# A change to a kernel

A Trainium2 kernel in Tile. Each change is traced through the code before it is run; then its result is given, and at the end why.

## The inputs

From the reference program:

~~~python
D_MODEL = 1024
BATCH = 1
SEQ = 256
DEPTH = 2
D_MIX = D_MODEL
HEAD_DIM = 64
A_HEADS = 6
A_DIM = A_HEADS * HEAD_DIM
IDX_HEADS = 4
IDX_DIM = 64
TOPK_MAX = 256
Q_BLOCK = 128
B_HEADS = 6
B_DK = 64
B_DV = 64
B_DIM = B_HEADS * B_DV
HGRN_CHUNK = 64
C_GROUPS = 4
C_DIM = D_MIX - A_DIM - B_DIM
C_GROUP_DIM = C_DIM // C_GROUPS
C_CHUNK = 128
ROPE_THETA = 10000.0
F_DENSE = 2816
N_EXPERTS = 8
TOP_K = 2
F_EXPERT = 3584
N_DENSE = (DEPTH + 1) // 2
N_MOE = DEPTH // 2
EPS = 1e-6
IN_WIDTHS = (A_DIM, HEAD_DIM, HEAD_DIM, IDX_HEADS * IDX_DIM, IDX_DIM, IDX_HEADS, B_HEADS * B_DK, B_HEADS * B_DK, B_HEADS * B_DV, B_HEADS * B_DV, 2 * C_DIM)
IN_DIM = sum(IN_WIDTHS)
N_MEM = 256
SC_WIDTH = D_MODEL // 2
SC_GROUPS = 8
CONV_K = 3
POOL_WIDTH = D_MODEL // 2
POOL_WINDOWS = (2, 4, 8, 16)
POOL_GROUP = POOL_WIDTH // len(POOL_WINDOWS)
EVEN_IN = 3 * SC_WIDTH + POOL_WIDTH
EVEN_MIX = SC_WIDTH + POOL_WIDTH
ML_HEADS = 4
ML_HEAD_DIM = 128
ML_WIDTH = ML_HEADS * ML_HEAD_DIM
def setup_inputs(seed=0):
    out = dict(first_inputs(seed))
    for name, value in second_inputs(seed + 1).items():
        if name != "x":
            out[name + "_2"] = value
    return out
def setup_inputs(seed=0):
    import zlib
    import numpy as np
    out = dict(_drawn_inputs(seed))
    spreads = {}
    factors = {'hgrn_out_norm': 4.284,
     'gmlp_vnorm_g': 5.027,
     'gmlp_vnorm_b': 3.792,
     'gmlp_b_s': 6.053,
     'norm_xattn_g_2': 8.0,
     'mem_norm_g_2': 5.849,
     'od_q_norm_g_2': 8.0,
     'od_kv_norm_g_2': 8.0,
     'od_ml_norm_g_2': 3.313}
    for name, (base, spread) in spreads.items():
        noise = np.random.default_rng([zlib.crc32(name.encode()), seed]).standard_normal(out[name].shape)
        drawn = base * np.exp(spread * noise) if base else spread * noise
        out[name] = __import__('jax').numpy.asarray(drawn.astype(out[name].dtype))
    for name, factor in factors.items():
        out[name] = (out[name] * factor).astype(out[name].dtype)
    return out
~~~

## The kernel

This version passes the check below. Parts that the changes do not touch are left out, as marked.

~~~python
import math
from contextlib import ExitStack
import concourse.bass as bass
import concourse.tile as tile
from concourse import mybir
from concourse.masks import make_identity
F32 = mybir.dt.float32
F32R = mybir.dt.float32r
I32 = mybir.dt.int32
U32 = mybir.dt.uint32
AF = mybir.ActivationFunctionType
OP = mybir.AluOpType
AX = mybir.AxisListType
P = 128
D = 1024
T = 256
EPS = 1e-6
NEG = -1.0e38
REPL = -3.0e38
BIG = -1.0e30
class Body:
    def __init__(self, ctx, tc, a, out):
        self.ctx, self.tc, self.nc, self.a, self.out = ctx, tc, tc.nc, a, out
        self.n = 0
        self.dbg = {}
    def pool(self, name, bufs=1, psum=False, ctx=None):
        kw = dict(space=bass.MemoryType.PSUM) if psum else {}
        return (ctx or self.ctx).enter_context(self.tc.tile_pool(name=name, bufs=bufs, **kw))
    def t(self, pool, shape, tag, dtype=F32, bufs=None):
        self.n += 1
        kw = {} if bufs is None else dict(bufs=bufs)
        return pool.tile(list(shape), dtype, name=f"{tag}_{self.n}", tag=tag, **kw)
    def c(self, shape, tag, dtype=F32):
        return self.t(self.cst, shape, tag, dtype)
    def acc(self, n=512):
        return self.t(self.psA, [P, 512], "acc")[:, :n]
    def ps(self):
        return self.t(self.psT, [P, 512], "ps")
    def dump(self, name, xs):
        if name in self.dbg:
            for b in range(2):
                self.nc.sync.dma_start(self.dbg[name][:, b, :], xs[b])
    def raw_tile(self, W, kt0, nkt, n0, n):
        key = (W.tensor.name, W.offset, kt0, nkt, n0, n)
        if key in self.early:
            return self.early.pop(key)
        r = self.raw([P, nkt, n])
        self.nc.sync.dma_start(r, W[kt0 * P:(kt0 + nkt) * P, n0:n0 + n].rearrange("(k p) n -> p k n", p=P))
        return r
    def raw(self, shape, dtype=F32):
        pools = self.rawps
        self.nraw += 1
        return self.t(pools[self.nraw % len(pools)], shape, "raw", dtype)
    def fetch(self, W, kt0, nkt, n0, n):
        r = self.raw_tile(W, kt0, nkt, n0, n)
        self.early[(W.tensor.name, W.offset, kt0, nkt, n0, n)] = r
    def wsplit(self, r, nkt, n):
        nc = self.nc
        step = max(1, 1024 // n)
        parts = []
        for k0 in range(0, nkt, step):
            m = min(step, nkt - k0)
            wh = self.t(self.whp, [P, m, n], "wh", F32R)
            wl = self.t(self.wlp, [P, m, n], "wl", F32R)
            nc.scalar.activation(wh, r[:, k0:k0 + m, :], AF.Copy)
            nc.vector.tensor_tensor(wl, r[:, k0:k0 + m, :], wh.bitcast(F32), op=OP.subtract)
            parts.append((wh, wl))
        return lambda k: tuple(w[:, k % step, :] for w in parts[k // step])
    def wtile(self, W, kt0, nkt, n0, n):
        return self.wsplit(self.raw_tile(W, kt0, nkt, n0, n), nkt, n)
    def mm3(self, ac, hi, lo, wh, wl, first, last):
        nc = self.nc
        nc.tensor.matmul(ac, hi, wh, start=first, stop=False)
        nc.tensor.matmul(ac, hi, wl, start=False, stop=False)
        nc.tensor.matmul(ac, lo, wh, start=False, stop=last)
    def g_lin_a(self, acts, W, kts, n0, n, accs, done=None, kstep=None):
        kstep = kstep or max(1, min(kts, 2048 // n))
        for k0 in range(0, kts, kstep):
            nk = min(kstep, kts - k0)
            wt = self.wtile(W, k0, nk, n0, n)
            for i, ac in enumerate(accs):
                for k in range(nk):
                    self.mm3(ac, *acts(i, k0 + k), *wt(k), k0 + k == 0, k0 + k == kts - 1)
            yield
        if done:
            done(accs)
    def lin_a(self, *a, **k):
        for _ in self.g_lin_a(*a, **k):
            pass
    def g_lin_b(self, hh, hl, W, kts, n0, nft, cb):
        nc = self.nc
        per = max(1, min(2, 2048 // (kts * P)))
        for f0 in range(0, nft, per):
            nf = min(per, nft - f0)
            acc = self.acc()
            wt = self.wtile(W, 0, kts, n0 + f0 * P, nf * P)
            for f in range(nf):
                ac = acc[:, f * T:(f + 1) * T]
                for k in range(kts):
                    lh, ll = (w[:, f * P:(f + 1) * P] for w in wt(k))
                    nc.tensor.matmul(ac, lh, hh[:, k, :], start=k == 0, stop=False)
                    nc.tensor.matmul(ac, lh, hl[:, k, :], start=False, stop=False)
                    nc.tensor.matmul(ac, ll, hh[:, k, :], start=False, stop=k == kts - 1)
            for f in range(nf):
                cb(f0 + f, acc[:, f * T:(f + 1) * T])
            yield
    def lin_b(self, *a):
        for _ in self.g_lin_b(*a):
            pass
    def down(self, acts, W, kts, nb, done, tail=1, hook=None, order=None):
        accs = [[self.acc() for _ in range(2)] for _ in range(nb)]
        starts = list(order or range(0, kts, 2))
        begin, end = starts[0], starts[-1] + 1
        head, rest = starts[:-tail], starts[-tail:]
        def mms(b, k, w):
            hi, lo = acts(b, k)
            for h in range(2):
                sl = slice(h * 512, (h + 1) * 512)
                self.mm3(accs[b][h], hi, lo, w[0][:, sl], w[1][:, sl], k == begin, k == end)
        for k0 in head:
            wt = self.wtile(W, k0, 2, 0, D)
            for k in range(2):
                for b in range(nb):
                    mms(b, k0 + k, wt(k))
            if hook:
                hook(k0)
        wts = [(k0, self.wtile(W, k0, 2, 0, D)) for k0 in rest]
        for b in range(nb):
            for k0, wt in wts:
                for k in range(2):
                    mms(b, k0 + k, wt(k))
        for b in range(nb):
            done(b, accs[b])
    def weave(self, *gens):
        live = [(g, n) for g, n in gens]
        while live:
            for item in list(live):
                g, n = item
                for _ in range(n):
                    if next(g, self) is self:
                        live.remove(item)
                        break
    def transpose(self, out, in_, m):
        self.nc.tensor.transpose(out, in_, self.ident[:m, :m])
    def split(self, src, hi, lo):
        self.nc.scalar.activation(hi, src, AF.Copy)
        self.nc.vector.tensor_tensor(lo, src, hi.bitcast(F32), op=OP.subtract)
    def to_T(self, src, n, hi, lo):
        for g in range(0, n, 4):
            m = min(4, n - g)
            pt = self.ps()
            for q in range(m):
                self.transpose(pt[:, q * P:(q + 1) * P], src[:, (g + q) * P:(g + q + 1) * P], P)
            v = pt[:, :m * P].rearrange("p (a b) -> p a b", b=P)
            self.split(v, hi[:, g:g + m, :], lo[:, g:g + m, :])
    def rpow(self, ss, n, scale, pool, tag):
        nc = self.nc
        ms = self.t(pool, [P, n], tag + "_m", bufs=2)
        nc.gpsimd.tensor_scalar(ms, ss, scale, EPS, op0=OP.mult, op1=OP.add)
        r = self.t(pool, [P, n], tag + "_r", bufs=2)
        nc.gpsimd.tensor_tensor(r, ms, self.mhalf.to_broadcast([P, n]), op=OP.pow)
        return r
    def rstd(self, x, d):
        nc = self.nc
# ... lines 165 to 173 left out
        nc.gpsimd.tensor_tensor(r, ms, self.mhalf, op=OP.pow)
        return r
    def diag(self, rs):
        dg = self.t(self.sm, [P, P], "dg", bufs=2)
        self.nc.vector.tensor_scalar(dg, self.ident, rs, None, op0=OP.mult)
        return dg
    def norm_block(self, x, n, put, rs=None):
        nc = self.nc
        rs = self.rstd(x, n * P) if rs is None else rs
        dg = self.diag(rs)
        for g in range(0, n, 4):
            m = min(4, n - g)
            pt = self.ps()
            for q in range(m):
                nc.tensor.matmul(pt[:, q * P:(q + 1) * P], x[:, (g + q) * P:(g + q + 1) * P], dg, start=True, stop=True)
            put(g, pt[:, :m * P].rearrange("p (a b) -> p a b", b=P))
        return rs
    def norm_T(self, xs, gcol, shcol=None, full=None, n=8, pools=None, tags=("hTh", "hTl"), known=(None, None)):
        nc = self.nc
# ... lines 193 to 195 left out
        for b, x in enumerate(xs):
            def put(g, pv, b=b):
                m = pv.shape[1]
                t32 = None
                if shcol is not None and full is None:
                    t32 = self.t(self.sm, [P, 4, P], "junk", bufs=2)
                for q in range(m):
# ... lines 203 to 205 left out
                    if full is not None:
                        if k % 2:
                            nc.vector.tensor_scalar(full[:, k, tk], v, gc, shcol[:, k:k + 1], op0=OP.mult, op1=OP.add)
                        else:
                            nc.scalar.activation(full[:, k, tk], v, AF.Identity, scale=gc, bias=shcol[:, k:k + 1])
                    elif shcol is None:
                        nc.scalar.activation(hh[:, k, tk], v, AF.Copy, scale=gc)
                        nc.vector.scalar_tensor_tensor(hl[:, k, tk], v, gc, hh[:, k, tk].bitcast(F32), op0=OP.mult, op1=OP.subtract)
                    else:
                        nc.scalar.activation(t32[:, q, :], v, AF.Identity, scale=gc, bias=shcol[:, k:k + 1])
                if t32 is not None:
# ... lines 217 to 220 left out
        if full is not None:
            return rss
        return hh, hl
    def tok(self, hh, hl):
        return lambda i, kt: (hh[:, kt, i * P:(i + 1) * P], hl[:, kt, i * P:(i + 1) * P])
    def resid(self, b, accs, gb=None):
        nc = self.nc
        for h, acc in enumerate(accs):
            xs = self.x[b][:, h * 512:(h + 1) * 512]
            if gb is None:
                nc.vector.tensor_tensor(xs, xs, acc, op=OP.add)
            else:
                tmp = self.t(self.sm, [P, 512], "junk", bufs=2)
                nc.vector.tensor_tensor(tmp, acc, gb[:, h * 512:(h + 1) * 512], op=OP.mult)
                nc.vector.tensor_tensor(xs, xs, tmp, op=OP.add)
    def bcast(self, pool, ap1d, n, tag):
        r = self.t(pool, [P, n], tag)
        self.nc.sync.dma_start(r, ap1d.partition_broadcast(P))
        return r
    def columns(self, tag, items):
        nc = self.nc
        rows = sum(n for _, _, n in items)
        with ExitStack() as ctx:
            r = self.t(self.pool("rows" + tag, 1, ctx=ctx), [rows, P], "rows")
            o = 0
# ... lines 246 to 256 left out
    def setup(self):
# ... lines 258 to 261 left out
        self.rawps = [self.pool("raw", 4)] * 4
        self.whp = self.pool("wh", 4)
        self.wlp = self.pool("wl", 4)
        self.psA = self.pool("psA", 4, psum=True)
        self.psT = self.pool("psT", 4, psum=True)
        self.early, self.nraw, self.cols = {}, 0, {}
        self.rows = lambda ap, s: ap.rearrange(s, p=P)
        self.ident = self.c([P, P], "ident")
# ... lines 270 to 281 left out
    def load_x(self):
        self.x = []
        for b in range(2):
            x = self.t(self.io, [P, D], f"x{b}")
            self.nc.sync.dma_start(x, self.a["x"][0, b * P:(b + 1) * P, :])
            self.x.append(x)
    def constants_a(self):
        nc, a = self.nc, self.a
        rows = self.rows
        self.columns("colsA", [
            ("g_mix", rows(a["g_norm_mix"], "l (t p) -> (l t) p"), 16),
            ("g_ffn", rows(a["g_norm_ffn"], "l (t p) -> (l t) p"), 16),
            ("lb", rows(a["hgrn_lb_logits"], "l (t p) -> (l t) p"), 6),
            ("b_s", a["gmlp_b_s"].rearrange("l g t -> (l g) t"), 8),
        ])
    def tables(self):
        nc, a = self.nc, self.a
        tctx = ExitStack()
        self.tmp = self.pool("tmp", 1, ctx=tctx)
        inv = self.bcast(self.tmp, a["rope_inv"][0], 48, "inv")
        self.rope = {}
        for tag, key, o, h in (("A", "positions", 0, 32), ("B", "positions_2", 32, 16)):
            pi = self.t(self.tmp, [P, 2], "pi" + tag, I32)
            nc.scalar.dma_start(pi, a[key][0].rearrange("(b p) -> p b", p=P))
            pf = self.t(self.tmp, [P, 2], "pf" + tag)
            nc.vector.tensor_copy(pf, pi)
# ... lines 308 to 350 left out
        for _ in range(4):
# ... lines 352 to 360 left out
    def g_ada(self, l, j, out):
        nc, a = self.nc, self.a
        ap, bufs, abufs = self.adap
# ... lines 364 to 373 left out
        if j in (2, 5):
            for h in range(2):
# ... lines 376 to 378 left out
                nc.scalar.activation(out[:, sl], pt, AF.Copy)
        else:
            pt = self.ps()
            for q in range(8):
                nc.tensor.matmul(pt[:, q:q + 1], ac[:, q * P:(q + 1) * P], self.one, start=True, stop=True)
            nc.vector.tensor_copy(out, pt[:, :8])
    def g_ada_norm(self, l, j):
        nc = self.nc
        sh = self.c([P, 8], f"sh{l}{j}")
        sc = self.c([P, 8], f"sc{l}{j}")
        gs = self.c([P, 8], f"gs{l}{j}")
        yield from self.g_ada(l, j + 1, sc)
        g = self.cols["g_ffn" if j else "g_mix"][:, l * 8:l * 8 + 8]
        nc.vector.scalar_tensor_tensor(gs, sc, 1.0, g, op0=OP.add, op1=OP.mult)
        yield from self.g_ada(l, j, sh)
        self.mod[l, j] = (sh, gs)
    def g_ada_gate(self, l, j):
        gb = self.t(self.gates[j], [P, D], f"gb{j}")
        yield from self.g_ada(l, j, gb)
        self.mod[l, j] = gb
    def side_step(self):
        while self.side:
            if next(self.side[0], self) is not self:
                return
            self.side.pop(0)
    def side_flush(self):
        while self.side:
            self.side_step()
    def rope_apply(self, src, dst, cs, sn, nh, h, pool, tag):
        nc = self.nc
        b2 = lambda ap, w: ap[:, None, :].to_broadcast([P, nh, w])
        t2 = self.t(pool, [P, nh, 2 * h], tag)
        nc.vector.tensor_tensor(t2[:, :, :h], src[:, :, h:], b2(sn[:, :h], h), op=OP.mult)
        nc.vector.tensor_tensor(t2[:, :, h:], src[:, :, :h], b2(sn[:, h:], h), op=OP.mult)
        nc.vector.tensor_tensor(dst, src, b2(cs, 2 * h), op=OP.mult)
        nc.vector.tensor_tensor(dst, dst, t2, op=OP.add)
    def g_attend(self, pool, j, nh, dv, logits, scale, bias, v, tag, res, halves=1, pb=1):
        nc = self.nc
        nb = j + 1
        S = nb * P
# ... lines 419 to 438 left out
        def finish(grp, pT):
            for q, (h, s) in enumerate(grp):
                nc.tensor.matmul(o[:, h * dv:(h + 1) * dv], pT[:, q, :], v(h, s), start=s == 0, stop=s == nb - 1)
# ... lines 442 to 456 left out
    def scaled(self, pool, o, rs, nh, dv, tag, bufs=None):
        r = self.t(pool, [P, nh, dv], tag, bufs=bufs)
        self.nc.vector.tensor_tensor(r, o[:, :nh * dv].rearrange("p (h d) -> p h d", d=dv),
                                     rs[:, :, None].to_broadcast([P, nh, dv]), op=OP.mult)
        return r.rearrange("p h d -> p (h d)")
    def g_dsa(self, pool, st):
        nc = self.nc
# ... lines 464 to 499 left out
    def g_dsa_block(self, pool, j, st):
# ... lines 501 to 504 left out
        S = (j + 1) * P
        score = self.t(pool, [P, T], "dsc", bufs=2)
        pts = []
        for h in range(4):
# ... lines 509 to 513 left out
            if h == 0:
                nc.vector.tensor_scalar(score[:, :S], v, 0.0, iw[:, j, 0:1], op0=OP.max, op1=OP.mult)
            else:
                rl = self.t(pool, [P, T], "drl", bufs=2)
                nc.scalar.activation(rl[:, :S], v, AF.Relu)
# ... lines 519 to 534 left out
        def logits(h, ps, j=j, S=S):
            bp = 64 * (h % 2)
            nc.tensor.matmul(ps, qkT[bp:bp + 64, h // 2, j * P:(j + 1) * P], qkT[bp:bp + 64, 3, :S], start=True, stop=True)
# ... lines 538 to 545 left out
    def lbounds(self):
        nc = self.nc
        lb = self.cols["lb"]
        d = self.c([P, 6], "lbd")
        nc.vector.tensor_tensor(d[:, 0:3], lb[:, 3:6], lb[:, 0:3], op=OP.subtract)
        nc.vector.tensor_scalar(d[:, 3:6], d[:, 0:3], -1.0, None, op0=OP.mult)
        return self.logsig(d, [P, 6], self.cst, "lbls")
    def logsig(self, f, shape, pool, tag, etag=None):
        nc = self.nc
        e = self.t(pool, shape, etag or tag + "e", bufs=3 if etag else None)
        nc.scalar.activation(e, f, AF.Abs)
        nc.scalar.activation(e, e, AF.Exp, scale=-1.0)
        nc.scalar.activation(e, e, AF.Ln, bias=self.one[:shape[0]])
        o = self.t(pool, shape, tag + "o")
        nc.vector.scalar_tensor_tensor(o, f, 0.0, e, op0=OP.min, op1=OP.subtract)
        return o
    def g_hgrn(self, pool, l, st):
        nc = self.nc
# ... lines 564 to 569 left out
        LB = self.t(pool, shp, "hLB")
# ... lines 571 to 573 left out
        else:
            b3 = lambda ap: ap[:, :, None].to_broadcast(shp)
            lbc = self.lbounds()
            A, C = b3(lbc[:, 0:3]), b3(lbc[:, 3:6])
# ... lines 578 to 592 left out
        B = self.t(pool, shp, "hf")
# ... lines 594 to 599 left out
        at = self.t(pool, [P, 12, 64], "hat")
        def products(src_s, src_t, job, level=0):
            for q in range(2):
                pt = self.ps()
                rw = slice(64 * q, 64 * q + 64)
                for c in range(6):
                    b, f = c // 3, c % 3
                    for u in range(1 if level == 6 else 2):
                        s0 = b * P + 64 * u
                        t0 = s0 + 64 if level == 6 else s0
                        nc.tensor.matmul(pt[64 * u:64 * u + 64, c * 64:(c + 1) * 64], src_s[rw, f, s0:s0 + 64], src_t[rw, f, t0:t0 + 64], start=True, stop=True)
                job(q * 6, pt[:, :384].rearrange("p (a b) -> p a b", b=64))
        def factors(j):
            L = 1 << j
            v = lambda ap: ap.rearrange("p f (n w) -> p (f n) w", w=2 * L)
            M = self.t(pool, shp, "hM", bufs=3)
            mid = v(B)[:, :, L - 1:L].to_broadcast([P, 3 * T // (2 * L), L])
            nc.vector.tensor_tensor(v(M)[:, :, :L], v(LB)[:, :, :L], mid, op=OP.add)
            if j < 7:
                nc.vector.tensor_tensor(v(M)[:, :, L:], v(B)[:, :, L:], mid, op=OP.subtract)
                nc.scalar.activation(fl(M), fl(M), AF.Exp)
            else:
                nc.scalar.activation(v(M)[:, :, :L], v(M)[:, :, :L], AF.Exp)
                nc.scalar.activation(v(M)[:, :, L:], v(B)[:, :, L:], AF.Exp)
            nc.vector.tensor_tensor(v(M)[:, :, L:], v(M)[:, :, L:], v(qT)[:, :, L:], op=OP.mult)
            return M
        while not st.get("fq"):
            yield
        idb = self.id64[:, None, :].to_broadcast([P, 6, 64])
        M = factors(0)
# ... lines 630 to 632 left out
        for j in range(8):
            cur = M
            if j < 7:
                M = factors(j + 1)
# ... lines 637 to 639 left out
            elif j == 6:
                x2 = self.t(pool, [P, 12, 64], "hLB")
                products(cur, cur, lambda c0, pv: nc.scalar.activation(x2[:64, c0:c0 + 6, :], pv[:64], AF.Copy), 6)
                nc.scalar.activation(x2[64:, :, :], at[64:, :, :], AF.Copy)
            else:
                a01 = self.t(pool, [P, 6, P], "hlso")
                for q in range(2):
# ... lines 647 to 669 left out
    def headnorm(self, pool, o, nh, d, tag, sqtag, otag, bufs=2):
        nc = self.nc
        sq = self.t(pool, [P, nh * d], sqtag, bufs=bufs)
        nc.scalar.activation(sq, o[:, :nh * d], AF.Square)
        ss = self.t(pool, [P, nh], tag + "ss", bufs=2)
        nc.vector.tensor_reduce(ss, sq.rearrange("p (h d) -> p h d", d=d), AX.X, OP.add)
        rs = self.rpow(ss, nh, 1.0 / d, pool, tag)
        return self.scaled(pool, o, rs, nh, d, otag, bufs)
    def g_gmlp(self, pool, l, st):
        nc, a = self.nc, self.a
# ... lines 680 to 720 left out
    def mixer_a(self, l, side):
        nc, a = self.nc, self.a
        sh1, gs1 = self.mod[l, 0]
        W = a["w_in"][l]
        hh, hl = self.norm_T(self.x, gs1, sh1)
        with ExitStack() as ctx:
            pool = self.pool(f"mixA{l}", 1, ctx=ctx)
            acts = self.tok(hh, hl)
# ... lines 729 to 760 left out
            def sides():
                for g in side:
                    yield from g
            with ExitStack() as dctx:
                dp = self.pool(f"dsa{l}", 1, ctx=dctx)
                gp = self.pool(f"gmlp{l}", 1, ctx=dctx)
                self.weave((stream(), 1), (self.g_dsa(dp, st), 3), (self.g_dsa_block(dp, 1, st), 2), (self.g_dsa_block(dp, 0, st), 2), (self.g_hgrn(pool, l, st), 1), (self.g_gmlp(gp, l, st), 1), (sides(), 1))
            g1 = self.mod[l, 2]
            self.down(self.tok(st["mh"], st["ml"]), a["w_out"][l], 8, 2, lambda b, ac: self.resid(b, ac, g1), order=(6, 0, 2, 4))
    def ffn(self, hh, hl, Wg, g0, Wu, u0, F, Wd, done):
        nc = self.nc
        with ExitStack() as ctx:
            pool = self.pool(f"ffn{self.n}", 1, ctx=ctx)
            acts = self.tok(hh, hl)
            aT = []
            pend = None
            def turn(s, th, tl, m):
                for b in range(2):
                    self.to_T(s[b], m, th[:, :, b * P:(b + 1) * P], tl[:, :, b * P:(b + 1) * P])
            for f0 in range(0, F, 512):
                n = min(512, F - f0)
                m = n // P
                ag = [self.acc(n) for _ in range(2)]
                for _ in self.g_lin_a(acts, Wg, 8, g0 + f0, n, ag, kstep=4):
                    self.side_step()
                if pend:
# ... lines 787 to 790 left out
                au = [self.acc(n) for _ in range(2)]
                for _ in self.g_lin_a(acts, Wu, 8, u0 + f0, n, au, kstep=4):
                    self.side_step()
                th = self.t(pool, [P, m, T], "fth", F32R, bufs=6)
# ... lines 795 to 799 left out
            def fa(i, kt):
                th, tl = aT[kt // 4]
                return th[:, kt % 4, i * P:(i + 1) * P], tl[:, kt % 4, i * P:(i + 1) * P]
            def hook(k0):
                if k0 == 0:
                    turn(*pend)
                self.side_step()
            self.down(fa, Wd, F // P, 2, done, hook=hook)
    def ffn_a(self):
        a = self.a
        sh, gs = self.mod[0, 3]
        hh, hl = self.norm_T(self.x, gs, sh)
        self.side = [self.g_ada_gate(0, 5), self.g_ada_norm(1, 0), self.g_ada_gate(1, 2), self.g_ada_norm(1, 3)]
        def done(b, ac):
            self.side_flush()
            self.resid(b, ac, self.mod[0, 5])
        self.ffn(hh, hl, a["ffn_w_gate"][0], 0, a["ffn_w_up"][0], 0, 2816, a["ffn_w_down"][0], done)
    def moe(self):
        nc, a = self.nc, self.a
        sh, gs = self.mod[1, 3]
        self.ovf = self.t(self.cst, [1, 1], "ovf", I32)
        self.rt = self.t(self.cst, [P, 2, 24], "route")
        mctx = ExitStack()
        more = self.pool("raw2", 4, ctx=mctx)
        pool = self.pool("moe", 1, ctx=mctx)
        if self.second:
            kv = self.mem_kv(1, (more, more), pool, ("raw", "raw"), ("y0", "y1"))
            next(kv)
        else:
            kv = iter(())
        self.setup_b()
        with ExitStack() as fctx:
            self.moe_start(pool, self.pool("raw3", 4, ctx=fctx), kv, sh, gs)
        self.rawps = self.rawps + [more] * 4
        self.ethp = self.pool("eth", 1, ctx=mctx)
        self.y = [self.t(pool, [P, D], f"y{b}") for b in range(2)]
        tail = None
        for e in range(8):
            if e == 4:
                for W in (a["moe_w_gate"][0, e], a["moe_w_up"][0, e]):
                    for k0 in (0, 4):
                        self.fetch(W, k0, 4, 0, 512)
                if tail:
                    tail()
                    tail = None
                self.overflow(pool, sh, gs)
                for _ in self.g_prep(pool, e, sh, gs):
                    pass
            tail = self.expert(pool, e, sh, gs, tail)
        g2 = self.mod[1, 5]
        if self.ends:
            gfin = self.bcast(pool, a["g_final"], D, "xg32")
        for b in range(2):
            nc.vector.tensor_tensor(self.y[b], self.y[b], g2, op=OP.mult)
            nc.vector.tensor_tensor(self.x[b], self.x[b], self.y[b], op=OP.add)
        tail()
        if self.ends:
            self.first_end(gfin)
        self.rawps = self.rawps[:4]
        mctx.close()
    def moe_start(self, pool, first, kv, sh, gs):
        a = self.a
        rawps, self.rawps = self.rawps, [first]
        for W in (a["moe_w_gate"][0, 0], a["moe_w_up"][0, 0]):
            for k0 in (0, 4):
                self.fetch(W, k0, 4, 0, 512)
        self.rawps = rawps
        def main():
            yield from self.g_route(sh, gs)
            yield from self.g_prep(pool, 0, sh, gs)
        self.weave((main(), 1), (kv, 1))
        xg = self.prepped[1]
        acts = lambda i, k: (xg[:, 0, k, :], xg[:, 1, k, :])
        self.first = [self.acc(), self.acc()]
        self.lin_a(acts, a["moe_w_gate"][0, 0], 8, 0, 512, self.first[:1])
        self.lin_a(acts, a["moe_w_up"][0, 0], 8, 0, 512, self.first[1:])
    def g_route(self, sh, gs):
        nc = self.nc
        G, slot = self.rt[:, :, 0:8], self.rt[:, :, 8:16]
        with ExitStack() as ctx:
            rp = self.pool("route", 1, ctx=ctx)
            wr = self.t(rp, [P, 8, 8], "wr")
            nc.scalar.dma_start(wr, self.a["moe_w_router"][0].rearrange("(k p) e -> p k e", p=P))
            hT = self.t(self.io, [P, 8, T], "hTh")
            rss = self.norm_T(self.x, gs, sh, full=hT)
            yield
            sel = self.t(rp, [P, 2, 8], "rsel")
# ... lines 887 to 905 left out
                nc.scalar.activation(e[:, 1:2], e[:, 1:2], AF.Exp)
                nc.vector.tensor_scalar(e[:, 2:3], e[:, 1:2], 1.0, None, op0=OP.add)
                nc.vector.reciprocal(e[:, 0:1], e[:, 2:3])
                nc.vector.tensor_tensor(e[:, 1:2], e[:, 1:2], e[:, 0:1], op=OP.mult)
                nc.vector.tensor_scalar(G[:, b, :], oh[:, 0, :], e[:, 0:1], None, op0=OP.mult)
                nc.vector.scalar_tensor_tensor(G[:, b, :], oh[:, 1, :], e[:, 1:2], G[:, b, :], op0=OP.mult, op1=OP.add)
                yield
            pr = self.ps()
            nc.tensor.matmul(pr[:, 0:8], self.tri_lt, sel[:, 0, :], start=True, stop=True)
            nc.tensor.matmul(pr[:, 8:16], self.ones[:, :P], sel[:, 0, :], start=True, stop=False)
            nc.tensor.matmul(pr[:, 8:16], self.tri_lt, sel[:, 1, :], start=False, stop=True)
            nc.tensor.matmul(pr[:, 16:24], self.ones[:, :P], sel[:, 0, :], start=True, stop=False)
            nc.tensor.matmul(pr[:, 16:24], self.ones[:, :P], sel[:, 1, :], start=False, stop=True)
            ns = self.t(rp, [P, 2, 8], "rns")
            nc.vector.tensor_scalar(ns, sel, -4096.0, 4096.0, op0=OP.mult, op1=OP.add)
            nc.vector.tensor_tensor(slot, pr[:, 0:16].rearrange("p (b e) -> p b e", e=8), ns, op=OP.add)
            mc = self.t(rp, [P, 1], "rmc")
            nc.vector.tensor_reduce(mc, pr[:, 16:24], AX.X, OP.max)
            nc.vector.tensor_scalar(mc, mc, 128.0, None, op0=OP.is_gt)
            nc.vector.tensor_copy(self.ovf, mc[0:1, :])
    def g_prep(self, pool, e, sh, gs, first=0):
        nc = self.nc
        oh = self.t(pool, [P, 2, P], "oh")
        on = self.t(pool, [P, 2, P], "ohn")
        io = self.iota
        if first:
            io = self.t(pool, [P, P], "iota2")
            nc.vector.tensor_scalar(io, self.iota, float(first), None, op0=OP.add)
        for b in range(2):
            nc.vector.tensor_scalar(oh[:, b, :], io, self.rt[:, b, 8 + e:9 + e], None, op0=OP.is_equal)
            nc.vector.tensor_scalar(on[:, b, :], oh[:, b, :], self.rt[:, b, 16:17], None, op0=OP.mult)
        pt = self.ps()
        for b in range(2):
            self.transpose(pt[:, b * P:(b + 1) * P], oh[:, b, :], P)
        for b in range(2):
            nc.tensor.matmul(pt[:, T:T + 1], oh[:, b, :], self.rt[:, b, e:e + 1], start=b == 0, stop=b == 1)
        gate = self.t(pool, [P, 1], "ohg", bufs=2)
        nc.vector.tensor_copy(gate, pt[:, T:T + 1])
        ohT = self.t(pool, [P, T], "ohT", F32R, bufs=2)
        nc.scalar.activation(ohT, pt[:, :T], AF.Copy)
        yield
        x32 = self.t(pool, [P, 8, P], "xg32")
        xg = None
        if not first:
            xg = self.t(self.io, [P, 2, 8, P], "hTl" if e % 2 else "hTh", F32R)
        for g in range(0, 8, 4):
            pt = self.ps()
            for q in range(4):
                for b in range(2):
                    nc.tensor.matmul(pt[:, q * P:(q + 1) * P], self.x[b][:, (g + q) * P:(g + q + 1) * P], on[:, b, :], start=b == 0, stop=b == 1)
            for q in range(4):
                k = g + q
                nc.scalar.activation(x32[:, k, :], pt[:, q * P:(q + 1) * P], AF.Identity, scale=gs[:, k:k + 1], bias=sh[:, k:k + 1])
            yield
        if not first:
            nc.scalar.activation(xg[:, 0], x32, AF.Copy)
            nc.vector.tensor_tensor(xg[:, 1], x32, xg[:, 0].bitcast(F32), op=OP.subtract)
        self.prepped = (x32, xg, ohT, gate)
    def expert(self, pool, e, sh, gs, tail):
        nc, a = self.nc, self.a
        x32, xg, ohT, gate = self.prepped
        acts = lambda i, k: (xg[:, 0, k, :], xg[:, 1, k, :])
        nxt = self.g_prep(pool, e + 1, sh, gs) if e < 7 and e != 3 else iter(())
        aT = []
        pend = None
        for g in range(7):
            f0 = g * 512
            if self.first:
                ag, au = self.first
                self.first = None
            else:
                ag, au = self.acc(), None
                self.lin_a(acts, a["moe_w_gate"][0, e], 8, f0, 512, [ag])
            s = self.t(pool, [P, 512], "es", bufs=2)
            nc.scalar.activation(s, ag, AF.Silu)
            if pend:
                self.to_T(*pend)
            if g == 0 and tail:
                tail()
            if au is None:
                au = self.acc()
                self.lin_a(acts, a["moe_w_up"][0, e], 8, f0, 512, [au])
            nc.vector.scalar_tensor_tensor(s, au, gate, s, op0=OP.mult, op1=OP.mult)
            th = self.t(self.ethp, [P, 4, P], "eth", F32R, bufs=8)
            tl = self.t(self.ethp, [P, 4, P], "etl", F32R, bufs=8)
            pend = (s, 4, th, tl)
            aT.append((th, tl))
            if g in (3, 4, 5, 6):
                next(nxt, None)
        acc = []
        def fa(i, k):
            th, tl = aT[k // 4]
            return th[:, k % 4, :], tl[:, k % 4, :]
        def hook(k0):
            if k0 == 0:
                self.to_T(*pend)
            next(nxt, None)
        self.down(fa, a["moe_w_down"][0, e], 28, 1, lambda b, ac: acc.extend(ac), hook=hook)
        def rest():
            parts = []
            for h in range(2):
                ohi = self.t(pool, [P, 512], f"eoh{h}", F32R)
                olo = self.t(pool, [P, 512], f"eol{h}", F32R)
                self.split(acc[h], ohi, olo)
                parts.append((ohi, olo))
            for b in range(2):
                for h, (ohi, olo) in enumerate(parts):
                    sl = slice(h * 512, (h + 1) * 512)
                    pt = self.ps()
                    nc.tensor.matmul(pt, ohT[:, b * P:(b + 1) * P], ohi, start=True, stop=False)
                    nc.tensor.matmul(pt, ohT[:, b * P:(b + 1) * P], olo, start=False, stop=True)
                    if e == 0:
                        nc.scalar.activation(self.y[b][:, sl], pt, AF.Copy)
                    elif e == 7:
                        tmp = self.t(self.sm, [P, 512], "junk", bufs=2)
                        nc.vector.tensor_tensor(tmp, pt, self.mod[1, 5][:, sl], op=OP.mult)
                        nc.vector.tensor_tensor(self.x[b][:, sl], self.x[b][:, sl], tmp, op=OP.add)
                    else:
                        nc.vector.tensor_tensor(self.y[b][:, sl], self.y[b][:, sl], pt, op=OP.add)
        return rest
    def overflow(self, pool, sh, gs):
        flag = self.nc.values_load(self.ovf[0:1, 0:1], min_val=0, max_val=1)
        with self.tc.If(flag > 0):
            for e in range(8):
                for _ in self.g_prep(pool, e, sh, gs, P):
                    pass
                self.expert_rest(pool, e)
    def expert_rest(self, pool, e):
        nc, a = self.nc, self.a
        x32, _, ohT, gate = self.prepped
        def raw(W, k0, nk, n0, n):
            r = self.t(self.whp, [P, nk, n], "wh")
            nc.sync.dma_start(r, W[k0 * P:(k0 + nk) * P, n0:n0 + n].rearrange("(k p) n -> p k n", p=P))
            return r
        acts = []
        for f0 in range(0, 3584, 512):
            s = self.t(pool, [P, 512], "es", bufs=2)
            for up, W in enumerate((a["moe_w_gate"][0, e], a["moe_w_up"][0, e])):
                ac = self.acc()
                for k0 in range(0, 8, 2):
                    r = raw(W, k0, 2, f0, 512)
                    for k in range(2):
                        nc.tensor.matmul(ac, x32[:, k0 + k, :], r[:, k, :], start=k0 + k == 0, stop=k0 + k == 7)
                if up:
                    nc.vector.scalar_tensor_tensor(s, ac, gate, s, op0=OP.mult, op1=OP.mult)
                else:
                    nc.scalar.activation(s, ac, AF.Silu)
            pt = self.ps()
            for q in range(4):
                self.transpose(pt[:, q * P:(q + 1) * P], s[:, q * P:(q + 1) * P], P)
            act = self.t(self.ethp, [P, 4, P], "eth", bufs=8)
            nc.vector.tensor_copy(act, pt.rearrange("p (a b) -> p a b", b=P))
            acts.append(act)
        accs = [self.acc() for _ in range(2)]
        for k in range(28):
            r = raw(a["moe_w_down"][0, e], k, 1, 0, D)
            for h in range(2):
                nc.tensor.matmul(accs[h], acts[k // 4][:, k % 4, :], r[:, 0, h * 512:(h + 1) * 512], start=k == 0, stop=k == 27)
        for h in range(2):
            sl = slice(h * 512, (h + 1) * 512)
            o = self.t(pool, [P, 512], "eoh0")
            nc.scalar.activation(o, accs[h], AF.Copy)
            for b in range(2):
                pt = self.ps()
                nc.tensor.matmul(pt, ohT[:, b * P:(b + 1) * P].bitcast(F32), o, start=True, stop=True)
                nc.vector.tensor_tensor(self.y[b][:, sl], self.y[b][:, sl], pt, op=OP.add)
    def setup_b(self):
        a, nc, rows = self.a, self.nc, self.rows
# ... lines 1074 to 1087 left out
    def first_end(self, gb):
# ... lines 1089 to 1092 left out
        for b in range(2):
            x, xg = self.x[b], xgs[:, b, :]
            ss = self.t(self.sm, [P, 4], "ss4", bufs=2)
            for h in range(2):
                sl = slice(h * 512, (h + 1) * 512)
                j0 = self.t(self.sm, [P, 512], "junk", bufs=2)
                nc.scalar.activation(j0, x[:, sl], AF.Square, accum_out=ss[:, h:h + 1])
                nc.vector.tensor_tensor(xg[:, sl], x[:, sl], gb[:, sl], op=OP.mult)
                j1 = self.t(self.sm, [P, 512], "junk", bufs=2)
                if h:
                    nc.vector.tensor_tensor_reduce(j1, xg[:, sl], xg[:, sl], 1.0, 0.0, OP.mult, OP.add, ss[:, 2 + h:3 + h])
                else:
                    nc.scalar.activation(j1, xg[:, sl], AF.Square, accum_out=ss[:, 2 + h:3 + h])
            r = self.t(self.sm, [P, 4], "rs4", bufs=2)
            col = lambda k: r[:, k:k + 1]
# ... lines 1108 to 1114 left out
            nc.vector.tensor_tensor(col(3), col(3), col(1), op=OP.mult)
            self.pre.append((xg, col(3)))
            nc.scalar.activation(x, xg, AF.Copy, scale=col(1))
        self.dump("E", self.x)
    def final_norm(self, gb, store=None):
        nc = self.nc
        for b in range(2):
            x = self.x[b]
            rs = self.rstd(x, D)
            for h in range(2):
                sl = slice(h * 512, (h + 1) * 512)
                nc.vector.scalar_tensor_tensor(x[:, sl], x[:, sl], rs, gb[:, sl], op0=OP.mult, op1=OP.mult)
                if store is not None:
                    nc.sync.dma_start(store[0, b * P:(b + 1) * P, sl], x[:, sl])
    def even(self):
        nc, a = self.nc, self.a
        W = a["ev_w_in_2"][0]
        with ExitStack() as ctx:
            pool = self.pool("even", 1, ctx=ctx)
            xs, rss = zip(*self.pre) if self.pre else (self.x, (None, None))
            hh, hl = self.norm_T(xs, self.cols["mix2"][:, 0:8], pools=(pool, pool), known=rss)
            mh = self.t(pool, [P, 8, T], "mh", F32R)
# ... lines 1137 to 1150 left out
            for g in range(4):
# ... lines 1152 to 1155 left out
                nc.vector.tensor_tensor(inv[:, g, :], inv[:, g, :], xb[:, g, :], op=OP.subtract)
                src, dst = dst, (s1 if dst is s0 else s0)
            gc = self.t(pool, [P, 4, T], "gc")
            self.lin_b(hh, hl, W, 8, 512, 4, lambda f, ps: nc.scalar.activation(gc[:, f, :], ps, AF.Copy))
# ... lines 1160 to 1171 left out
            for f in range(4):
                nc.vector.tensor_scalar(cv[:, f, :], u[:, f, :], w[:, 8 + f:9 + f], None, op0=OP.mult)
                nc.vector.scalar_tensor_tensor(cv[:, f, 1:], u[:, f, :T - 1], w[:, 4 + f:5 + f], cv[:, f, 1:], op0=OP.mult, op1=OP.add)
                nc.vector.scalar_tensor_tensor(cv[:, f, 2:], u[:, f, :T - 2], w[:, f:f + 1], cv[:, f, 2:], op0=OP.mult, op1=OP.add)
            def gate(f, ps):
                nc.vector.tensor_tensor(cv[:, f, :], cv[:, f, :], ps, op=OP.mult)
                self.split(cv[:, f, :], mh[:, f, :], ml[:, f, :])
            self.lin_b(hh, hl, W, 8, 0, 4, gate)
            self.down(self.tok(mh, ml), a["ev_w_out_2"][0], 8, 2, self.resid, order=(4, 6, 0, 2))
    def mem_kv(self, l, hpools, opool=None, htags=("hTh", "hTl"), otags=("kT", "kv")):
# ... lines 1182 to 1187 left out
        W = a["xattn_wkv_2"][l]
        kT = self.t(opool, [P, 4, T], otags[0]) if opool else self.raw([P, 4, T])
        yield from self.g_lin_b(hh, hl, W, 8, 0, 4, lambda f, ps: nc.scalar.activation(kT[:, f, :], ps, AF.Copy))
        nc.gpsimd.dma_start(self.kvd[l][:, :1024], kT.rearrange("p h t -> p (h t)"))
        ac = [self.acc() for _ in range(2)]
        yield from self.g_lin_a(self.tok(hh, hl), W, 8, 512, 512, ac)
        v = self.t(opool, [P, 2, 512], otags[1]) if opool else self.raw([P, 2, 512])
        for b in range(2):
            nc.vector.tensor_copy(v[:, b, :], ac[b])
        nc.gpsimd.dma_start(self.kvd[l][:, 1024:], v.rearrange("p b n -> p (b n)"))
    def xattn(self, l):
        nc, a = self.nc, self.a
        sc = 128 ** -0.5
        with ExitStack() as ctx:
            pool = self.pool(f"xat{l}", 1, ctx=ctx)
            kv = self.t(pool, [P, 2048], "xkv")
# ... lines 1204 to 1241 left out
            for h in range(4):
                po = self.ps()
                for s in range(2):
                    nc.tensor.matmul(po[:, :T], v[:, s, h * P:(h + 1) * P], pTs[h][:, s, :], start=s == 0, stop=s == 1)
                self.split(po[:, :T], mh[:, h, :], ml[:, h, :])
            self.down(self.tok(mh, ml), a["xattn_wo_2"][l], 4, 2, self.resid)
    def ffn_b(self, l):
        a = self.a
        hh, hl = self.norm_T(self.x, self.cols["ffn2"][:, l * 8:l * 8 + 8])
        W = a["ffn_w_gate_up_2"][l]
        self.ffn(hh, hl, W, 0, W, 2816, 2816, a["ffn_w_down_2"][l], self.resid)
    def odd(self):
# ... lines 1254 to 1256 left out
        W = a["od_w_in_2"][0]
        with ExitStack() as ctx:
            pool = self.pool("odd", 1, ctx=ctx)
            fctx = ExitStack()
            fpool = self.pool("mlaf", 1, ctx=fctx)
            gq = self.t(fpool, [P, 2, 392], "gq")
# ... lines 1263 to 1296 left out
            fctx.close()
            with ExitStack() as actx:
                apool = self.pool("matt", 1, ctx=actx)
                self.weave((self.g_mla(apool, st), 1), (self.g_mlstm(pool, apool, st), 1))
            self.down(self.tok(st["mh"], st["ml"]), a["od_w_out_2"][0], 8, 2, self.resid, order=(4, 6, 0, 2))
    def g_ml_gates(self, pool, gq, st):
# ... lines 1303 to 1315 left out
        B = self.t(pool, [4, T], "mB")
# ... lines 1317 to 1319 left out
        M = self.t(pool, [4, T], "mM")
# ... lines 1321 to 1425 left out
    def g_mla(self, pool, st):
        nc = self.nc
        qT, kT, vS = st["mla"]
        for j in (1, 0):
            S = (j + 1) * P
            def logits(h, ps, j=j, S=S):
                nc.tensor.matmul(ps, qT[:, h, j * P:(j + 1) * P], kT[:, h, :S], start=True, stop=True)
# ... lines 1433 to 1438 left out
    def run(self, stages="ABCDEFGHIJK"):
        on = lambda s: s in stages
        self.mod, self.side, self.pre, self.ends, self.second = {}, [], None, on("E"), on("J")
        self.setup()
        self.dram = self.ctx.enter_context(self.tc.tile_pool(name="dram", bufs=1, space=bass.MemoryType.DRAM))
        gctx = ExitStack()
        actx = ExitStack()
        gates5 = self.pool("gates5", 1, ctx=gctx)
        adap = self.pool("adaw", 1, ctx=actx)
        self.gates = {5: gates5, 2: self.pool("gates2", 1, ctx=actx)}
        self.kvd = {}
        self.constants_a()
        with ExitStack() as kctx:
            kp = self.pool("kv0", 1, ctx=kctx)
            self.adap = (self.pool("ada0", 1, ctx=kctx), 11, 2)
            if on("G"):
                for _ in self.mem_kv(0, (kp, kp), kp):
                    pass
            self.tables()
            self.load_x()
            if on("A"):
                for _ in self.g_ada_norm(0, 0):
                    pass
        self.adap = (adap, 3, 1)
        need = lambda *g: [None for x in g for _ in x]
# ... lines 1464 to 1500 left out
def body(tc, a, out, stages=None, dbg=None):
    with ExitStack() as ctx:
        b = Body(ctx, tc, a, out)
        b.dbg = dbg or {}
        b.run(*([stages] if stages else []))
_INS = ['x', 'c', 'positions', 'w_ada', 'b_ada', 'g_norm_mix', 'g_norm_ffn', 'w_in', 'w_out', 'hgrn_lb_logits',
# ... lines 1507 to 1512 left out
_OUTS = [((1, 256, 1024), 'float32')]
def _rope_inv():
    import numpy as np
    f = [10000.0 ** (-np.arange(n) / n) for n in (32, 16)]
    return np.concatenate(f).astype(np.float32)[None, :]
def kernel(**inputs):
# ... lines 1519 to 1526 left out
    for name in _INS + ["rope_inv"]:
        a = _np.ascontiguousarray(inputs[name])
        arrays[f"in_{name}_dram"] = a
        args[name] = nc.dram_tensor(f"in_{name}_dram", a.shape, _mybir.dt.from_np(a.dtype), kind="ExternalInput").ap()
    shape, dtype = _OUTS[0]
    out = nc.dram_tensor("out_0_dram", shape, _mybir.dt.from_np(_np.dtype(dtype)), kind="ExternalOutput").ap()
# ... lines 1533 to 1537 left out
~~~

## The check

Each version is built for the chip and then run in the instruction-level simulator with its race detector on. The run must end, and the outputs must be finite and agree with the reference within bounds. A version can fail by a data race, a semaphore race, a deadlock, NaN or inf, wrong values, a read of memory that it has not written, or a refusal by the build. The simulator fills memory that was never written with NaN and refuses most reads of bytes that still belong to an earlier tile. Tile gives a tile its slot at its first write; tiles of one tag take their slots in the order in which the code first writes them, while other ready work may be reordered; a deadlock over slots is found when the kernel is built.

## Change 1, to the kernel above

~~~diff
--- before.py
+++ after.py
@@ -67,7 +67,13 @@
             parts.append((wh, wl))
         return lambda k: tuple(w[:, k % step, :] for w in parts[k // step])
     def wtile(self, W, kt0, nkt, n0, n):
+        key = (W.tensor.name, W.offset, kt0, nkt, n0, n, "split")
+        if key in self.early:
+            return self.early.pop(key)
         return self.wsplit(self.raw_tile(W, kt0, nkt, n0, n), nkt, n)
+    def fetch_split(self, W, kt0, nkt, n0, n):
+        w = self.wtile(W, kt0, nkt, n0, n)
+        self.early[(W.tensor.name, W.offset, kt0, nkt, n0, n, "split")] = w
     def mm3(self, ac, hi, lo, wh, wl, first, last):
         nc = self.nc
         nc.tensor.matmul(ac, hi, wh, start=first, stop=False)
@@ -834,17 +840,18 @@
         self.ethp = self.pool("eth", 1, ctx=mctx)
         self.y = [self.t(pool, [P, D], f"y{b}") for b in range(2)]
         tail = None
+        flag = nc.values_load(self.ovf[0:1, 0:1], min_val=0, max_val=1)
         for e in range(8):
             if e == 4:
-                for W in (a["moe_w_gate"][0, e], a["moe_w_up"][0, e]):
+                Wg, Wu = a["moe_w_gate"][0, e], a["moe_w_up"][0, e]
+                self.fetch_split(Wg, 0, 4, 0, 512)
+                self.fetch(Wg, 4, 4, 0, 512)
+                for k0 in (0, 4):
+                    self.fetch(Wu, k0, 4, 0, 512)
+                for W in (Wg, Wu):
                     for k0 in (0, 4):
-                        self.fetch(W, k0, 4, 0, 512)
-                if tail:
-                    tail()
-                    tail = None
-                self.overflow(pool, sh, gs)
-                for _ in self.g_prep(pool, e, sh, gs):
-                    pass
+                        self.fetch(W, k0, 4, 512, 512)
+                self.overflow(pool, sh, gs, flag)
             tail = self.expert(pool, e, sh, gs, tail)
         g2 = self.mod[1, 5]
         if self.ends:
@@ -939,9 +946,10 @@
             self.transpose(pt[:, b * P:(b + 1) * P], oh[:, b, :], P)
         for b in range(2):
             nc.tensor.matmul(pt[:, T:T + 1], oh[:, b, :], self.rt[:, b, e:e + 1], start=b == 0, stop=b == 1)
-        gate = self.t(pool, [P, 1], "ohg", bufs=2)
+        v = "v" if first else ""
+        gate = self.t(pool, [P, 1], "ohg" + v, bufs=1 if first else 2)
         nc.vector.tensor_copy(gate, pt[:, T:T + 1])
-        ohT = self.t(pool, [P, T], "ohT", F32R, bufs=2)
+        ohT = self.t(pool, [P, T], "ohT" + v, F32R, bufs=1 if first else 2)
         nc.scalar.activation(ohT, pt[:, :T], AF.Copy)
         yield
         x32 = self.t(pool, [P, 8, P], "xg32")
@@ -960,12 +968,15 @@
         if not first:
             nc.scalar.activation(xg[:, 0], x32, AF.Copy)
             nc.vector.tensor_tensor(xg[:, 1], x32, xg[:, 0].bitcast(F32), op=OP.subtract)
-        self.prepped = (x32, xg, ohT, gate)
+        if first:
+            self.over = (x32, ohT, gate)
+        else:
+            self.prepped = (x32, xg, ohT, gate)
     def expert(self, pool, e, sh, gs, tail):
         nc, a = self.nc, self.a
         x32, xg, ohT, gate = self.prepped
         acts = lambda i, k: (xg[:, 0, k, :], xg[:, 1, k, :])
-        nxt = self.g_prep(pool, e + 1, sh, gs) if e < 7 and e != 3 else iter(())
+        nxt = self.g_prep(pool, e + 1, sh, gs) if e < 7 else iter(())
         aT = []
         pend = None
         for g in range(7):
@@ -1023,18 +1034,18 @@
                     else:
                         nc.vector.tensor_tensor(self.y[b][:, sl], self.y[b][:, sl], pt, op=OP.add)
         return rest
-    def overflow(self, pool, sh, gs):
-        flag = self.nc.values_load(self.ovf[0:1, 0:1], min_val=0, max_val=1)
+    def overflow(self, pool, sh, gs, flag):
         with self.tc.If(flag > 0):
             for e in range(8):
-                for _ in self.g_prep(pool, e, sh, gs, P):
-                    pass
-                self.expert_rest(pool, e)
-    def expert_rest(self, pool, e):
+                with ExitStack() as ctx:
+                    for _ in self.g_prep(pool, e, sh, gs, P):
+                        pass
+                    self.expert_rest(pool, self.pool(f"over{e}", 2, ctx=ctx), e)
+    def expert_rest(self, pool, wpool, e):
         nc, a = self.nc, self.a
-        x32, _, ohT, gate = self.prepped
+        x32, ohT, gate = self.over
         def raw(W, k0, nk, n0, n):
-            r = self.t(self.whp, [P, nk, n], "wh")
+            r = self.t(wpool, [P, nk, n], "ow")
             nc.sync.dma_start(r, W[k0 * P:(k0 + nk) * P, n0:n0 + n].rearrange("(k p) n -> p k n", p=P))
             return r
         acts = []
~~~

### Trace

1. The hunks, in order.
- `wtile`/`fetch_split`: a split can be cached under a "split" key; touches tags "raw", "wh", "wl" (4 slots each for wh and wl).
- `moe`: `values_load` moves before the expert loop. At e == 4: one pre-split, seven raw fetches; `tail()` and `g_prep(4)` before/after the overflow are removed.
- `g_prep`: with `first`, tags "ohgv" [P,1] and "ohTv" [P,256] F32R, bufs 1, in pool "moe".
- `g_prep` end: the overflow result goes to `self.over`.
- `expert`: expert 3 now prepares expert 4 through `nxt`.
- `overflow`/`expert_rest`: pool `over{e}`, 2 bufs, tag "ow", opened inside the `If`, replaces "wh".

2. Cache keys. `g_lin_a` for n=512, kts=8 has `kstep = min(8, 2048 // 512) = 4`, so it calls `wtile(W,0,4,f0,512)` and `wtile(W,4,4,f0,512)`. Expert 4, g=0: gate k0=0 pops the "split" key; gate k0=4, up 0, up 4 pop raw keys. g=1 (f0=512) pops the four keys with n0=512. All eight entries are consumed, each with matching offsets.

3. The flag. `self.ovf` is written at the end of `g_route` (`tensor_copy(self.ovf, mc[0:1, :])`), inside `moe_start`, whose `weave` runs `main()` to exhaustion. The load is traced afterwards, so the byte is written before the read. It sits in `cst` and has no second writer among the printed lines.

4. Raw slots before the `If`. `self.rawps` is four entries of pool "raw" (4 bufs) plus four of "raw2" (4 bufs); `pools[nraw % 8]` over eight consecutive calls gives four tiles to each pool. One (the `fetch_split` raw) is read by `wsplit` before the `If`; seven stay live across it. Earlier raw tiles belong to expert 3's `down` and were read by `wsplit`, all traced before. So 4 + 4 slots suffice. Inside the `If`, `raw` draws from `wpool`, and `self.raw` is not called.

5. wh/wl slots. `wsplit(r, 4, 512)`: `step = 1024 // 512 = 2`, so two wh and two wl tiles, live across the `If`. They need expert 3's `down` matmuls to release slots; those matmuls write `accs` and precede the `If`. Inside the `If` nothing uses "wh" any more. After it, gate k0=4 needs two more: 4 of 4. No shortage here.

6. `g_prep(4)` through `nxt`. The generator has three yields; `next` runs at g=3,4,5,6, and the fourth call runs the tail that writes `xg` and sets `self.prepped`. For e+1=4 the tag is "hTh"; expert 3 reads "hTl"; expert 2's "hTh" tile finished its reads. `x32` ("xg32", 1 slot) is last read by the two `xg` writes, before the `If`, so the overflow's `x32` tiles can take the slot. "oh" and "ohn" are consumed inside `g_prep`.

7. "ohT"/"ohg" with bufs=2. Live across the `If`: ohT of expert 3 (read in `rest`) and ohT of expert 4: two of two. The overflow uses "ohTv"/"ohgv", each read within the same e iteration of `expert_rest`, one slot being enough. `self.over` keeps `self.prepped` intact for `expert(4)`.

8. The removed `tail()`. Does anything it released now stay held across the `If`? After `expert(3)`, `tail` is `rest`, which holds `acc`, filled by `done(b, accs[b])` with `accs = [[self.acc() for _ in range(2)] for _ in range(nb)]`, nb=1: two "acc" tiles. Their readers are `self.split(acc[h], ohi, olo)` in `rest`. Before the change `tail()` ran ahead of `overflow`, so psA entered the `If` with 0 of 4 slots held. Now `tail` runs in `expert(4)` at `if g == 0 and tail`, after the `If`: 2 of 4 slots held throughout.

9. psA demand inside the `If`. Per f0, `ac = self.acc()` for gate, read by the Silu; then for up, read by `scalar_tensor_tensor`. At most two are needed, and each is released inside. Then `accs = [self.acc() for _ in range(2)]`: both are first written at k=0 and need two slots; the last gate and up tiles are released by then, since `acts[6]` only depends on `s`. Both are read by `activation(o, accs[h])`. Demand 2, free 2: by count it fits exactly. How the builder assigns slots to tiles inside an `If` while others of the tag stay live across it is not printed; the Trainium skill does not say.

10. Other tags inside the `If`. "es" (2): expert 3's last `s` was read by `to_T(*pend)` in the hook. "eth" (8): expert 3's seven tiles were read by `down`; the overflow takes seven. "eoh0" (1): the last holder is the tail of expert 2, run in `expert(3)`, released. "ps" (4): none held across. All of these close.

11. Order on `self.y`. The `If` adds into `y[b]`, written first by the e == 0 copy in `expert(1)`. Expert 3's contribution is now added after the overflow's; the additions commute up to rounding, and e == 0's overwrite still comes first.

12. SBUF growth. "ohTv": 256 × 4 = 1,024 B; "ohgv": 4 B plus padding; "ow": [P,2,512] or [P,1,1024] fp32 = 4,096 B × 2 = 8,192 B, one pool at a time. About 9 KiB is added. Open at that point by printed lines: raw 4×8 = 32 KiB, raw2 32 ([P,8,T] F32R 8 KiB fits), wh+wl 32, eth+etl 8×2×2 = 32, io x 8 + hTh/hTl 16 = 24, gates5 4, moe pool: y 8, xg32 4, es 4, eoh/eol 8, oh/ohn 2, ohT 2, iota2 0.5 = 28.5. Sum 184.5 KiB. The Trainium skill, "SBUF — State Buffer", gives about 208 KiB usable per partition. Pools `sm` (junk 4 KiB, dg 1 KiB, more) and `cst` are defined in left-out lines of `setup` and `setup_b`; the total cannot be formed. The seen part is 189.5 + 9 = 198.5 KiB, leaving about 9.5 KiB for `cst` and the rest. In `moe_start`, raw3 (32 KiB) stands where `eth` (32 KiB) later stands, together with the route pool, so the peak there has only a little more than the base sum.

13. After the `If`, psA in `expert(4)` g=0: `ag` takes a third slot, `tail()` frees two, `au` follows. This needs 3 of 4 and closes. Gate matmuls read the pre-split wh/wl, written before the `If` under the cached closure.

14. Weighing. No printed line gives a certain fault: keys match, slot counts fit in every tag, and all first reads have writers. The riskiest new access is the pair `accs` in `expert_rest`, taking the last two psA slots while expert 3's two stay held; it is closed by `self.psA = self.pool("psA", 4, psum=True)` and by the in-block release of each `ac`. The next risk is the 9 KiB of SBUF against an unseen remainder, which would be a build refusal; after it a slot deadlock at the `If`. The forecast is a pass, with modest confidence.

Verdict before the run: it passes the check (chance of passing: 57 in 100).

### Result

The version deadlocked.

~~~text
DeadlockException: Deadlock detected!
Tile acc_2231_10303 (needed by I-10254, BassTileConditionalBlock from kernel.py::1038) is waiting for a slot of tag 'acc' of pool 'psA' (bufs=4); only 1 of that tag's slots is held (by acc_2136_9913), but this control-flow block can't start until as many are free as its body uses.
Tile wh_3324_14203 (needed by I-14205, InstActivation from kernel.py::65) is waiting for a slot of tag 'wh' of pool 'wh' (bufs=4); all of that tag's slots are held by wh_2210_10232, wh_2212_10236, wh_3310_14156, wh_3312_14160.
Tile raw_3370_14395 (needed by I-14396, InstDMACopy from kernel.py::48) is waiting for a slot of tag 'raw' of pool 'raw2' (bufs=4); all of that tag's slots are held by raw_2215_10242, raw_2216_10244, raw_2217_10246, raw_2218_10248.
Tile raw_3396_14497 (needed by I-14498, InstDMACopy from kernel.py::48) is waiting for a slot of tag 'raw' of pool 'raw' (bufs=4); all of that tag's slots are held by raw_2219_10250, raw_2220_10252, raw_3357_14341, raw_3362_14363.
If the tiles on a line above must be live at the same time, raise bufs= for their tag or give some of them another tag.
  line 1544, in kernel: with _tile.TileContext(nc) as tc:
~~~

## Trying a fix

The first line of the message is the cause: the conditional block needs acc_2231 but cannot start while acc_2136 is held. Its body writes gate, up and `accs` tiles of tag "acc" for eight experts, far more than four tiles, so the block likely asks for all 4 slots of psA before it starts. `expert(3)` leaves two "acc" tiles whose readers are in `rest`. The change removed `tail()` before `overflow`, so those readers are traced in `expert(4)`. The `split` of `acc[0]` also writes "eoh0", a tag the body writes earlier, so it cannot move ahead of the block. The "wh" and "raw" lines are followers: expert 4 cannot consume its weights. A repair must trace `rest` before the block; a separate overflow "eoh0" tag would only permit reordering.

~~~diff
--- before.py
+++ after.py
@@ -852,4 +852,6 @@
                     for k0 in (0, 4):
                         self.fetch(W, k0, 4, 512, 512)
+                tail()
+                tail = None
                 self.overflow(pool, sh, gs, flag)
             tail = self.expert(pool, e, sh, gs, tail)
~~~

With `tail()` traced first, both "acc" tiles of expert 3, its "eoh0" tiles and its "ps" tiles have readers before the block, so 4 of 4 psA slots can come free. The pre-split, seven fetches, early flag load and early `g_prep(4)` stay. "wh" is absent from the body, and expert 4 can then release it. No storage is added by the patch. The remaining risk is the change's 9 KiB of SBUF or another fault behind the deadlock; a pass is likely. Chance of passing: 82 in 100.

The patched version passed the check.

The run confirms that, with `tail()` traced before the block, the deadlock is gone and no second fault appears; it was not run on a chip. The patch cures the fault for the check. It gives up the change's deferral of expert 3's `rest` past the block and past expert 4's first gate matmuls. The early flag load, the fetches and the early `g_prep(4)` stay. The try's "must trace `rest` before the block" goes too far. An overflow tag apart from "eoh0" would take away the order that keeps the `split` of `acc[0]` behind the block, and might also have let the block start; it is untested.

## Why change 1 failed

The deciding rule comes from the message: a control-flow block "can't start until as many are free as its body uses". `expert_rest` takes 8 × (7 × 2 + 2) = 128 "acc" tiles from a pool with bufs=4, so by that count all four must be free. The message agrees: one slot was held, and the three free ones did not suffice. The holder, acc_2136, is `acc[0]` of expert 3, by counting the tile numbers back from wh_2210. Its reader writes "eoh0", whose turn comes after the block's "eoh0" tiles, and the block waits for the slot that this reader would free. That closes the circle. Before the change, `tail()` stood ahead of `self.overflow` and psA entered the block empty.

On a chip. The build stops while the instructions are being ordered, so no program exists and nothing reaches a chip.

The trace in hindsight. Step 8 found the place: two "acc" tiles left with readers traced after the `If`. Step 9 then closed it with "Demand 2, free 2: by count it fits exactly". That counted the tiles live at once inside the block, as if slots were handed out one by one as in straight-line code. Step 9 admitted that the builder's handling was unknown, yet step 14 called the risk closed by the pool's four slots. Step 8's "2 of 4 slots held throughout" does not match the message, which shows one holder: the `split` of `acc[1]` writes "eoh1" and "eol1", which the body does not use, so it could be ordered ahead of the block. Step 13's "third slot" rests on the same count of two. Step 10 checked only that "eoh0" is free at entry and missed that the tail's "eoh0" write now has to follow the block's, so its "All of these close" and step 14's "slot counts fit in every tag" are false.

The printed code showed the constraint. The original ran `tail()` before the block and excluded expert 3 from `nxt` with `e != 3`. The change gave the overflow its own tags, "ow", "ohTv" and "ohgv", where expert 4's "wh", "ohT" and "ohg" tiles are now held across the `If`. "acc" got neither treatment.

Step 12's sum holds: 184.5 KiB plus the 5 KiB of "junk" and "dg" gives its 189.5. The patched version has the same pools and passed, so space was no fault.

To carry over. When a change moves a tile's last reader from before a `tc.If` block to after it, list every tag that the block's body also allocates from. Count free slots at entry against the body's use of that tag, here all of its bufs, not against the number live at one moment. A reader traced after the block is not by itself a deadlock: it may still be ordered ahead. It is stuck when something it needs comes after the block, as here its turn for a slot of "eoh0".
